# A change to a kernel

A Trainium2 kernel in Tile for eight cores. Each change is traced through the code before it is run; then its result is given, and at the end why.

## The inputs

From the reference program:

~~~python
D_MODEL = 1024
BATCH = 1
SEQ = 128
DEPTH = 1
DEC_BATCH = 1
DEC_SEQ = 2048
PAST_LEN = 256
GRID_W = 64
MIX_WIDTH = D_MODEL
POOL_WINDOWS = (2, 4, 8, 16)
POOL_WIDTH = MIX_WIDTH // 4
POOL_GROUP = POOL_WIDTH // len(POOL_WINDOWS)
ATTN_WIDTH = MIX_WIDTH - POOL_WIDTH
N_HEADS = 6
HEAD_DIM = ATTN_WIDTH // (2 * N_HEADS)
V_DIM = 2 * HEAD_DIM
IN_WIDTH = POOL_WIDTH + 3 * ATTN_WIDTH
N_EXPERTS = 16
CAPACITY_FACTOR = 2
D_EXPERT = D_MODEL
ROPE_BASE = 10000.0
EPS = 1e-6
Q_BLOCK = 128
kernel_name = "hybrid_pool_diffattn_ec_moe_diffusion_step"
_drawn_inputs = setup_float32
def setup_float32(seed: int = 0) -> dict:
    key = jax.random.key(0)
    ks = jax.random.split(key, 32)
    f32 = jnp.float32
    nrm = lambda k, shape, s: jax.random.normal(k, shape, f32) * s
    D = D_MODEL
    return {
        "x_prompt": nrm(ks[0], (BATCH, SEQ, D), 1.0),
        "x_sample": nrm(ks[1], (DEC_BATCH, DEC_SEQ, D), 1.0),
        "cache_k": nrm(ks[2], (DEC_BATCH, DEPTH, PAST_LEN, N_HEADS, 2, HEAD_DIM), 1.0),
        "cache_v": nrm(ks[3], (DEC_BATCH, DEPTH, PAST_LEN, N_HEADS, V_DIM), 1.0),
        "c": nrm(ks[4], (DEC_BATCH, D), 1.0),
        "c_ctx": nrm(ks[5], (D,), 1.0),
        "norm1_g": 1.0 + nrm(ks[6], (DEPTH, D), 0.02),
        "norm2_g": 1.0 + nrm(ks[7], (DEPTH, D), 0.02),
        "w_ada": nrm(ks[8], (DEPTH, D, 6 * D), 0.5 * D ** -0.5),
        "b_ada": nrm(ks[9], (DEPTH, 6 * D), 0.02),
        "w_in": nrm(ks[10], (DEPTH, D, IN_WIDTH), D ** -0.5),
        "q_norm_g": 1.0 + nrm(ks[11], (DEPTH, HEAD_DIM), 0.02),
        "k_norm_g": 1.0 + nrm(ks[12], (DEPTH, HEAD_DIM), 0.02),
        "lambda_q1": nrm(ks[13], (DEPTH, HEAD_DIM), 0.1),
        "lambda_k1": nrm(ks[14], (DEPTH, HEAD_DIM), 0.1),
        "lambda_q2": nrm(ks[15], (DEPTH, HEAD_DIM), 0.1),
        "lambda_k2": nrm(ks[16], (DEPTH, HEAD_DIM), 0.1),
        "subln_g": 1.0 + nrm(ks[17], (DEPTH, V_DIM), 0.02),
        "w_pool": nrm(ks[18], (DEPTH, len(POOL_WINDOWS), POOL_GROUP, POOL_GROUP), POOL_GROUP ** -0.5),
        "pool_scale": 1.0 + nrm(ks[19], (DEPTH, POOL_WIDTH), 0.1),
        "w_out": nrm(ks[20], (DEPTH, MIX_WIDTH, D), MIX_WIDTH ** -0.5),
        "w_router": nrm(ks[21], (DEPTH, D, N_EXPERTS), D ** -0.5),
        "w_gate": nrm(ks[22], (DEPTH, N_EXPERTS, D, D_EXPERT), D ** -0.5),
        "w_up": nrm(ks[23], (DEPTH, N_EXPERTS, D, D_EXPERT), D ** -0.5),
        "w_down": nrm(ks[24], (DEPTH, N_EXPERTS, D_EXPERT, D), D_EXPERT ** -0.5),
    }
def setup_float32(seed=0):
    import zlib
    import numpy as np
    out = dict(_drawn_inputs(seed))
    spreads = {}
    factors = {'cache_k': 6.348,
     'cache_v': 5.296,
     'norm1_g': 2.875,
     'norm2_g': 8.0,
     'q_norm_g': 8.0,
     'k_norm_g': 3.16,
     'lambda_q1': 8.0,
     'lambda_k1': 8.0,
     'lambda_q2': 8.0,
     'lambda_k2': 8.0,
     'subln_g': 8.0,
     'pool_scale': 4.328}
    for name, (base, spread) in spreads.items():
        noise = np.random.default_rng([zlib.crc32(name.encode()), seed]).standard_normal(out[name].shape)
        drawn = base * np.exp(spread * noise) if base else spread * noise
        out[name] = __import__('jax').numpy.asarray(drawn.astype(out[name].dtype))
    for name, factor in factors.items():
        out[name] = (out[name] * factor).astype(out[name].dtype)
    return out
def setup_inputs():
    return {k: jnp.asarray(v).astype(jnp.bfloat16) for k, v in setup_float32(0).items()}
~~~

## The kernel

This version passes the check below. Parts that the changes do not touch are left out, as marked.

~~~python
import math
import numpy as np
import concourse.bass as bass
from concourse import mybir
from concourse.libnrt import ArmIdentity, get_dma_mask_from_physical
from concourse.kernels.custom_comms.mesh import (
    tile_mesh_allgather_device,
    tile_mesh_reducescatter_device,
)
BF = mybir.dt.bfloat16
F16 = mybir.dt.float16
F32 = mybir.dt.float32
# ... lines 13 to 15 left out
OP = mybir.AluOpType
# ... lines 17 to 20 left out
NT = 272
# ... lines 22 to 30 left out
def _consts():
# ... lines 32 to 56 left out
    cs = np.zeros((8, 128, 2, NT), np.float32)
    cs[:, :, 0] = 1.0
    for r in range(8):
        for o in (0, 64):
            cs[r, o : o + 64, 0, :256] = np.cos(ang[r * 256 : r * 256 + 256]).T
            cs[r, o : o + 64, 1, :256] = np.sin(ang[r * 256 : r * 256 + 256]).T
    c["rope"] = cs.reshape(8, 128, 2 * NT)
# ... lines 64 to 76 left out
    for g, w in enumerate((2, 4, 8, 16)):
        ms = pool_mat(2048, w)
        mp = pool_mat(128, w)
        for r in range(8):
            own = np.arange(r * 256, r * 256 + 256)
            for cc in range(2):
                bands[r, g, :, cc, :] = ms[np.ix_(own, own[cc * 128 : cc * 128 + 128])].T
            pown = np.arange(r * 16, r * 16 + 16)
            bandc[r, g, 0:16, 256:272] = mp[np.ix_(pown, pown)].T
            ph = np.concatenate([np.arange(r * 16 - 8, r * 16), np.arange(r * 16 + 16, r * 16 + 24)])
            for k, s in enumerate(ph):
                if 0 <= s < 128:
                    bandc[r, g, 16 + k, 256:272] = mp[pown, s]
            sh = np.concatenate([np.arange(r * 256 - 8, r * 256), np.arange(r * 256 + 256, r * 256 + 264)])
            for k, s in enumerate(sh):
                if 0 <= s < 2048:
                    bandc[r, g, 32 + k, 0:256] = ms[own, s]
    c["bands"] = np.ascontiguousarray(bands.transpose(0, 2, 1, 3, 4)).reshape(8, 128, 2048)
    c["bandc"] = np.ascontiguousarray(bandc.transpose(0, 2, 1, 3)).reshape(8, 48, 4 * NT)
    p = np.arange(128)
    c["cand"] = np.stack([(p % 64).astype(np.int64) << s for s in (24, 18, 12, 6, 0)], 1).astype(np.int32)
    b1 = np.zeros((128, 128), np.float16)
    b1[:64, :64] = 1
    b1[64:, 64:] = 1
    c["blk1"] = b1
    sel = np.zeros((128, 2), np.float16)
    sel[0, 0] = 1
    sel[64, 1] = 1
    c["sel2"] = sel
    c["tri"] = (p[:, None] < p[None, :]).astype(np.float16)
    c["iota"] = np.broadcast_to(np.arange(256, dtype=np.float16)[None], (128, 256)).copy()
    tv = np.zeros((128, 17, 3), np.float32)
    for cc in range(16):
        tv[:, cc, 0] = p % 16
        tv[:, cc, 1] = ((cc % 2) * 1024 + (cc // 2) * 128 + p) // 16
        tv[:, cc, 2] = ((cc // 2) * 256 + (cc % 2) * 128 + p) // 16
    tv[:, 16, 0] = p % 16
    tv[:, 16, 1] = 128 + p // 16
    tv[:, 16, 2] = p // 16
    c["tokid"] = tv.reshape(128, 51)
    c["fsel"] = (p[:, None] % 16 == np.arange(16)[None]).astype(np.float16)
    c["sel2f"] = sel.astype(np.float32)
    c["ident32"] = np.eye(128, dtype=np.float32)
    return c
def kernel(tc, ins, outs):
    nc = tc.nc
    pid = nc.partition_id()
    V, S, P, G, Y = nc.vector, nc.scalar, nc.tensor, nc.gpsimd, nc.sync
    CN = {k: nc.inline_tensor(v, name="cst_" + k) for k, v in _consts().items()}
# ... lines 126 to 133 stand in the diff
    base = tc.alloc_tile_pool(name="base", bufs=1, side="left")
    def cload(name, shape, dt, pool=base, eng=None):
        t = pool.tile(shape, dt, name="t_" + name)
        (eng or Y).dma_start(out=t[:], in_=CN[name][:])
        return t
    kv = tc.alloc_tile_pool(name="kv", bufs=1, side="right")
    ph1 = tc.alloc_tile_pool(name="ph1", bufs=1, side="right")
    wk1 = tc.alloc_tile_pool(name="wk1", bufs=2, side="right")
    px_ = tc.alloc_tile_pool(name="pmix", bufs=1, side="left")
    xkp = tc.alloc_tile_pool(name="xkp", bufs=1, side="left")
    mo1 = tc.alloc_tile_pool(name="modp", bufs=1, side="left")
    cc2 = mo1.tile([128, 2, 8], BF, name="cc2")
    Y.dma_start(out=cc2[:, 0, :], in_=ins["c"][0, :].rearrange("(p j) -> p j", j=8))
    Y.dma_start(out=cc2[:, 1, :], in_=ins["c_ctx"][:].rearrange("(p j) -> p j", j=8))
    wada = mo1.tile([128, 8, 768], BF, name="wada")
    wav = ins["w_ada"][0].rearrange("(p j) n -> p j n", j=8)
    for q in range(2):
        Y.dma_start(out=wada[:, 4 * q : 4 * q + 4], in_=wav[:, 4 * q : 4 * q + 4])
    bada = mo1.tile([2, 768], BF, name="bada")
    S.dma_start(out=bada[:], in_=bcast(ins["b_ada"][0, :], 768, 2))
    xt = base.tile([128, 3, 1024], BF, name="xt")
    xs_in = ins["x_sample"][0]
    xp_in = ins["x_prompt"][0]
    cmat = base.tile([128, 3, 128], F16, name="cmat")
    S.dma_start(out=cmat[:], in_=CN["cmat"][:])
    S.dma_start(out=xt[:, 0:2, :], in_=xs_in[bass.ds(pid * 256, 256), :].rearrange("(c p) d -> p c d", p=128))
    S.dma_start(out=xt[0:16, 2, :], in_=xp_in[bass.ds(pid * 16, 16), :])
    G.dma_start(out=xt[16:24, 2, :], in_=xp_in[bass.ds(((pid + 7) % 8) * 16 + 8, 8), :])
    G.dma_start(out=xt[24:32, 2, :], in_=xp_in[bass.ds(((pid + 1) % 8) * 16, 8), :])
    G.dma_start(out=xt[32:40, 2, :], in_=xs_in[bass.ds(((pid + 7) % 8) * 256 + 248, 8), :])
    G.dma_start(out=xt[40:48, 2, :], in_=xs_in[bass.ds(((pid + 1) % 8) * 256, 8), :])
    ident = cmat[:, 0, :]
    blk4 = cmat[:, 1, :]
    rotT = cmat[:, 2, :]
    ident32 = cload("ident32", [128, 128], F32, base, S)
    rowt = ph1.tile([24, 128], BF, name="rowt")
    G.memset(rowt[:], 0.0)
    S.dma_start(out=rowt[0:8, :], in_=ins["norm1_g"][0, :].rearrange("(j p) -> j p", p=128))
    for k, nme in ((8, "q_norm_g"), (9, "k_norm_g")):
        S.dma_start(out=rowt[k : k + 1, :].rearrange("o (h d) -> o h d", h=2), in_=ins[nme][0:1, :].rearrange("o (h d) -> o h d", h=1).broadcast_to([1, 2, 64]))
    S.dma_start(out=rowt[10:11, :], in_=ins["subln_g"][0:1, :])
    S.dma_start(out=rowt[16:24, :], in_=ins["norm2_g"][0, :].rearrange("(j p) -> j p", p=128))
    S.dma_start(out=rowt[11:13, :], in_=ins["pool_scale"][0, :].rearrange("(j p) -> j p", p=128))
    win = ph1.tile([128, 8, 2560], BF, name="win")
    wiv = ins["w_in"][0].rearrange("(j p) n -> p j n", p=128)
    Y.dma_start(out=win[:, 0:4, 1024:1792], in_=wiv[:, 0:4, 1024:1792])
    Y.dma_start(out=win[:, 4:8, 1024:1792], in_=wiv[:, 4:8, 1024:1792])
    rope = ph1.tile([128, 2, NT], F32, name="rope")
    Y.dma_start(out=rope[:], in_=CN["rope"][bass.ds(pid, 1), :, :].rearrange("o p (a t) -> p (o a) t", a=2))
    Y.dma_start(out=win[:, :, 256:1024], in_=wiv[:, :, 256:1024])
    Y.dma_start(out=win[:, :, 1792:2560], in_=wiv[:, :, 1792:2560])
    Y.dma_start(out=win[:, :, 0:256], in_=wiv[:, :, 0:256])
# ... lines 186 to 195 left out
    ps = tc.alloc_tile_pool(name="ps1", bufs=2, space=bass.MemoryType.PSUM)
    modr = ph1.tile([16, 768], F32, name="modr")
    with tc.high_priority():
# ... lines 199 to 205 left out
        pm0 = ps.tile([128, 512], F32, name="z", bufs=4)
        pm1 = ps.tile([128, 512], F32, name="ssq")
# ... lines 208 to 212 left out
        tile_mesh_allgather_device(tc, modr[:], mrow[:], "R s f -> S (R s) f", replica_groups=ALL8)
# ... lines 214 to 220 left out
    for ch in range(3):
# ... lines 222 to 226 left out
    for ch in range(3):
# ... lines 228 to 232 left out
    for j in range(8):
        px = ps.tile([128, 512], F32, name="rot")
        for ch in range(3):
# ... lines 236 to 241 left out
    prow = ps.tile([128, 1024], BF, name="ssq")
# ... lines 243 to 251 left out
    pmc = ps.tile([128, 512], F32, name="ssq")
# ... lines 253 to 258 left out
    with tc.high_priority():
# ... lines 260 to 267 left out
        for E, a, b, s in ((G, 256, 288, 1), (V, 288, 304, 0)):
            bsc = [x.rearrange("p (j o) -> p j o", o=1).broadcast_to([128, 8, b - a]) for x in (s1[:, s, :], modf[:, s, 0:8])]
            E.tensor_tensor(xnT[:, :, a:b], xnT[:, :, a:b], bsc[0], OP.mult)
            E.tensor_tensor(hT[:, :, a:b], xnT[:, :, a:b], bsc[1], OP.add)
    Y.dma_start(out=modall[:].rearrange("r s f -> (r s) f"), in_=modr[:])
# ... lines 273 to 294 left out
    Y.dma_start(out=ck[:], in_=ins["cache_k"][0, 0].rearrange("(c p) h n d -> p c (h n d)", p=128))
    Y.dma_start(out=cv[:], in_=ins["cache_v"][0, 0].rearrange("(c p) h d -> p c (h d)", p=128))
# ... lines 297 to 308 left out
    Y.dma_start(out=KT[64:65], in_=CN["ones"][:, 0 : 96 * NT].rearrange("o (r i t) -> o r i t", r=8, i=12))
    Y.dma_start(out=KC[64:65], in_=CN["ones"][:, 0 : 12 * 256].rearrange("o (i t) -> o i t", i=12))
    for i, nme in enumerate(("lambda_q1", "lambda_k1", "lambda_q2", "lambda_k2")):
        Y.dma_start(out=lamv[:, i, :], in_=ins[nme][0:1, :])
    Y.dma_start(out=bands[:], in_=CN["bands"][bass.ds(pid, 1), :, :].rearrange("o p (g c t) -> p (o g) c t", g=4, c=2))
    Y.dma_start(out=bandc[:], in_=CN["bandc"][bass.ds(pid, 1), :, :].rearrange("o p (g t) -> p (o g) t", g=4))
    for g in range(4):
        o = 64 * (g % 2)
        Y.dma_start(out=wpb[o : o + 64, g // 2, o : o + 64], in_=ins["w_pool"][0, g])
# ... lines 318 to 324 left out
    def cache_k():
        for c in range(2):
            for q in range(2):
                pk = ps.tile([128, 1024], BF, name="z", bufs=4)
# ... lines 329 to 332 left out
    def qk_a(m):
        z = ps.tile([128, 512], F32, name="z", bufs=4)
# ... lines 335 to 339 left out
    def qk_b(m):
        z, sq = st[m]
        w = 1 if m >= 6 else 0
        pm = ps.tile([128, 512], F32, name="ssq")
# ... lines 344 to 352 left out
    def qk_c(m):
# ... lines 354 to 356 left out
        pr = ps.tile([128, 512], F32, name="rot")
# ... lines 358 to 363 left out
    def qk_chunks(ms, after={}):
# ... lines 365 to 373 left out
    def v_part(ch):
        n = NR[ch]
        a = ch * 128
        pv = ps.tile([128, 512], F32, name="z", bufs=4)
        for j in range(8):
            P.matmul(pv[:n], hT[:, j, a : a + n], win[:, j, 1792:2304], start=(j == 0), stop=(j == 7))
        pw = ps.tile([128, 512], F32, name="z", bufs=4)
# ... lines 381 to 421 left out
    with tc.collective(replica_groups=ALL8, shared_outs=[KT[0:64], VSf, VPf], sems=4) as cc:
        ik = []
        def send_k(g):
            hs = slice(6 * g, 6 * g + 6)
            ik.append(cc.remote_dma_broadcast_einops(KT[0:64, :, hs], kown[:, hs], remote_sem=cc.sems[g], repeat="R p h t -> S p R h t"))
        iv = []
        def send_v():
            v_part(1)
            iv.append(cc.remote_dma_broadcast_einops(VSf, vown[:].rearrange("p c h d -> p (c h d)"), remote_sem=cc.sems[2], repeat="R p f -> S p R f"))
# ... lines 431 to 433 left out
        ps.release()
        ps1 = tc.alloc_tile_pool(name="psA", bufs=1, space=bass.MemoryType.PSUM)
        ps2 = tc.alloc_tile_pool(name="psB", bufs=3, space=bass.MemoryType.PSUM)
        i2 = cc.remote_dma_broadcast_einops(VPf, vpo[:].rearrange("p h d -> p (h d)"), remote_sem=cc.sems[3], repeat="R p f -> S (R p) f")
        for g in range(2):
            cc.wait_inc(cc.sems[g], ik[g], acquire=[KT[0:64, :, 6 * g : 6 * g + 6]])
        p1 = pass1(0)
        for ch in range(3):
# ... lines 442 to 461 left out
        cc.wait_inc(cc.sems[2], iv[0], acquire=[VSf])
        cc.wait_inc(cc.sems[3], i2, acquire=[VPf])
# ... lines 464 to 467 left out
    scst = [
# ... lines 469 to 471 left out
        cload("tri", [128, 128], F16),
# ... lines 473 to 475 left out
    fsel = cload("fsel", [128, 16], F16)
# ... lines 477 to 486 left out
    w0 = tc.alloc_tile_pool(name="w0", bufs=1, side="left")
    W = {}
    wsrc = {"g": "w_gate", "u": "w_up", "d": "w_down"}
    def load_w(nm, pool, after=None):
        t = pool.tile([128, 8, 1024], BF, name="w" + nm)
        src = ins[wsrc[nm[0]]][0, int(nm[1])].rearrange("(j p) n -> p j n", p=128)
        for q in range(2):
            d = Y.dma_start(out=t[:, 4 * q : 4 * q + 4], in_=src[:, 4 * q : 4 * q + 4])
            if after is not None:
                sync_after(d, after)
        W[nm] = t
    def sync_after(d, after):
        tc.add_manual_dep(
            d.ins, after.ins.name,
            mybir.DependencyInfo(mybir.DependencyClass.Sync, mybir.DependencyReason.DATA),
            reason="keeps the DMA queues free for the exchange",
        )
# ... lines 504 to 510 left out
    def extra():
# ... lines 512 to 536 left out
        Y.dma_start(out=outs[2][0, 0].rearrange("t h n d -> t (h n) d"), in_=cko[:])
        cvo = pat.tile([128, 6, 128], BF, name="cvo")
        G.tensor_copy(cvo[:], VP[:, :, 0:128])
        Y.dma_start(out=outs[3][0, 0], in_=cvo[:])
# ... lines 541 to 615 left out
    def mod_rows(parts):
        t = pat.tile([16, 1024], F32, name="mbq")
        o = 0
        for r, lo, hi in parts:
            Y.dma_start(out=t[:, o : o + hi - lo], in_=bcast(modall[r, 1, lo:hi], hi - lo, 16))
# ... lines 621 to 630 left out
    def extra2():
        wt2 = pat.tile([128, 2, 1024], BF, name="mbq")
        Y.dma_start(out=wt2[:, 0], in_=ins["w_out"][0, bass.ds(pid * 128, 128), :])
# ... lines 634 to 657 left out
        G.tensor_tensor(rme[:, 1], rm[:], rme[:, 0], OP.subtract)
        with tc.collective(replica_groups=ALL8, shared_outs=[rlog[:]], sems=1) as cc:
            ir = cc.remote_dma_broadcast_einops(rlog[:], rme[:].rearrange("p k e -> p (k e)"), remote_sem=cc.sems[0], repeat="R p f -> S p R f")
            cc.wait_inc(cc.sems[0], ir, acquire=[rlog[:]])
        yield
        xT2 = pat.tile([128, 2, 1024], BF, name="mbq")
        for ch in range(2):
            pw = ps2.tile([128, 1024], BF, name="s1")
            for j in range(8):
                P.transpose(pw[:, j * 128 : j * 128 + 128], xt[:, ch, j * 128 : j * 128 + 128], identb2[:])
            V.tensor_copy(xT2[:, ch], pw[:])
            yield
            yield
        for ch in range(2):
            pm_ = ps2.tile([128, 512], F32, name="s1")
            for j in range(8):
                P.matmul(pm_[:, 0:32], xT2[:, ch, j * 128 : j * 128 + 128], wxh[:, j].rearrange("p k e -> p (k e)"), start=(j == 0), stop=(j == 7))
            V.tensor_copy(xlog[:, ch], pm_[:, 16:32])
            V.tensor_tensor(xlog[:, ch], xlog[:, ch], pm_[:, 0:16], OP.add)
            yield
        gm = mod_rows(((2, 512, 768), (3, 0, 768)))
        x1 = pat.tile([16, 1024], F32, name="x1q")
        for hf in range(2):
            cs = slice(hf * 512, hf * 512 + 512)
            pq = ps2.tile([128, 512], F32, name="s1")
            for j in range(8):
                P.matmul(pq[:16], mixT[:, j, 256:272], wout[:, j, cs], start=(j == 0), stop=(j == 7))
                if j == 3:
                    yield
            V.tensor_tensor(x1[:, cs], pq[:16], gm[:, cs], OP.mult)
            G.tensor_tensor(x1[:, cs], x1[:, cs], xt[:16, 2, cs], OP.add)
            yield
        scm = mod_rows(((5, 256, 768), (6, 0, 512)))
        G.tensor_scalar(scm[:], scm[:], 1.0, None, OP.add)
        G.tensor_tensor(scm[:], scm[:], g2b[0:16], OP.mult)
        sq = pat.tile([16, 1], F32, name="sq")
        yield
        yield
        S.activation(hb2[:], x1[:], AF.Square, accum_out=sq[:])
        S.activation(sq[:], sq[:], AF.Ln, scale=1.0 / 1024, bias=eps[:16])
        S.activation(sq[:], sq[:], AF.Exp, scale=-0.5)
# ... lines 699 to 706 stand in the diff
            P.transpose(tp[:, j * 16 : j * 16 + 16], x1[:, j * 128 : j * 128 + 128], ident32[:16, :16])
        x1T = pat.tile([128, 8, 16], F32, name="x1Tq")
        V.tensor_copy(x1T[:], tp[:, 0:128].rearrange("p (j q) -> p j q", q=16))
        yield
        V.scalar_tensor_tensor(x1[:], x1[:], sq[:], scm[:], OP.mult, OP.mult)
        shm = mod_rows(((4, 0, 768), (5, 0, 256)))
        hd = G.tensor_tensor(hb2[:], x1[:], shm[:], OP.add)
        yield
        lg = ps2.tile([128, 512], F32, name="s1")
        for j in range(8):
            P.matmul(lg[:16, 0:16], x1T[:, j, :], wr2[:, 1, j, :], start=(j == 0), stop=(j == 7))
        l2 = pat.tile([16, 16], F32, name="l2q")
        V.scalar_tensor_tensor(l2[:], lg[:16, 0:16], sq[:], cb[:16, 1, :], OP.mult, OP.add)
        nm2 = pat.tile([16, 1], F32, name="nm2q")
        V.tensor_reduce(nm2[:], l2[:], AX.X, OP.max, negate=True)
        sm2 = pat.tile([16, 1], F32, name="sm2q")
        S.activation(aff[:16, 2, :], l2[:], AF.Exp, bias=nm2[:], accum_out=sm2[:])
        yield
        V.reciprocal(sm2[:], sm2[:])
        V.tensor_scalar(aff[:16, 2, :], aff[:16, 2, :], sm2[:], None, OP.mult)
        yield
        tq = ps2.tile([128, 512], F32, name="s1")
        P.transpose(tq[0:16, 0:16], aff[:16, 2, :], ident32[:16, :16])
        V.tensor_copy(affT[:, 256:272], tq[0:16, 0:16])
        yield
        for j in range(8):
            sc = G.tensor_tensor(woutg[:, j, :], wout[:, j, :], mbs[:, 0, :], OP.mult)
            sync_after(sc, hd)
            yield
            yield
    def finish(h):
        Oh = O.pop(h)
        osb = at.tile([128, 2, 258], F32, name="osb", bufs=2)
        S.copy(osb[:, 0], Oh[0][:, 0:258])
        V.tensor_copy(osb[:, 1], Oh[1][:, 0:258])
        rc = at.tile([128, 2, 2], F32, name="rc")
        V.reciprocal(rc[:], osb[:].rearrange("p n (q d) -> p n q d", d=129)[:, :, :, 128])
        V.tensor_scalar(rc[:, 1, :], rc[:, 1, :], nlam[:], None, OP.mult)
        oc = at.tile([128, 2, 128], F32, name="oc")
        os_ = at.tile([128, 2], F32, name="os")
        oj = at.tile([128, 128], F32, name="oj")
        for qc in range(2):
            V.tensor_scalar(oc[:, qc], osb[:, 0, qc * 129 : qc * 129 + 128], rc[:, 0, qc : qc + 1], None, OP.mult)
            V.scalar_tensor_tensor(oc[:, qc], osb[:, 1, qc * 129 : qc * 129 + 128], rc[:, 1, qc : qc + 1], oc[:, qc], OP.mult, OP.add)
            S.activation(oj[:], oc[:, qc], AF.Square, accum_out=os_[:, qc : qc + 1])
        S.activation(os_[:], os_[:], AF.Ln, scale=1.0 / 128, bias=eps[:])
        S.activation(os_[:], os_[:], AF.Exp, scale=-0.5)
        on = at.tile([128, 2, 128], F16, name="on")
        for qc in range(2):
            V.tensor_scalar(on[:, qc], oc[:, qc], os_[:, qc : qc + 1], None, OP.mult)
        return on
    def finish_t(h, on):
        tp = ps2.tile([128, 1024], F16, name="s2")
        for qc in range(2):
            P.transpose(tp[:, qc * 128 : qc * 128 + 128], on[:, qc], ident)
        V.tensor_scalar(mixT[:, 2 + h, 0:256], tp[:, 0:256], slg, 1.0 - LAM0, OP.mult, OP.mult)
    ext = extra()
    ext2 = extra2()
    woutg = wout[:].bitcast(F16)
    hb2 = mid.tile([16, 1024], BF, name="hb2")
    Y.dma_start(out=wout[:], in_=ins["w_out"][0].rearrange("(j p) n -> p j n", p=128))
    Y.dma_start(out=g2b[:], in_=bcast(ins["norm2_g"][0, :], 1024))
    Y.dma_start(out=wrb[:], in_=ins["w_router"][0].rearrange("(j p) n -> p j n", p=128))
    def load_mod(t, s, pn):
        f = t[:].rearrange("p a b -> p (a b)")
        Y.dma_start(out=f[:, 0:256], in_=bcast(modall[2, s, 512:768], 256, pn))
        Y.dma_start(
            out=f[:, 256:4096].rearrange("p (r f) -> p r f", r=5),
            in_=modall[3:8, s, :].rearrange("(o r) f -> o r f", o=1).broadcast_to([pn, 5, 768]),
        )
    load_mod(mbs, 0, 128)
    def between(h):
        if h == 1:
# ... lines 780 to 789 stand in the diff
            for s in range(2):
                for j in range(8):
                    G.tensor_scalar(wr2[:, s, j, :], wrb[:, j, :], m2c[:, s, j : j + 1], None, OP.mult)
            wrf = at.tile([128, 8, 16], F32, name="wrf", bufs=1)
            G.tensor_copy(wrf[:], wrb[:])
            crow = at.tile([1, 2, 16], F32, name="crow", bufs=1)
            for s in range(2):
                pc = ps2.tile([128, 512], F32, name="s1")
                for j in range(8):
                    P.matmul(pc[0:1, 0:16], sh2c[:, s, j : j + 1], wrf[:, j, :], start=(j == 0), stop=(j == 7))
                V.tensor_copy(crow[:, s], pc[0:1, 0:16])
            pc = ps2.tile([128, 512], F32, name="s1")
            P.matmul(pc[:, 0:32], onesr[:], crow[:].rearrange("p s e -> p (s e)"), start=True, stop=True)
            V.tensor_copy(cb[:].rearrange("p s e -> p (s e)"), pc[:, 0:32])
    NEXT = (1, 1, 1, 1, 1, 2, 1, 2, 1, 2, 1, 2, 1, 2, 1, 1, 1, 1)
    nxt = iter(())
    done = None
    for g in range(110):
        if g < 108:
            if g % 18 == 0:
                for _ in nxt:
                    pass
                nxt = pass1(g // 18 + 1) if g < 90 else iter(())
            scores(g)
            for _ in range(NEXT[g % 18]):
                next(nxt, None)
        if g >= 6:
            next(ext, None)
        if g >= 48:
            next(ext2, None)
        if done and g % 18 == 8:
            finish_t(*done)
            between(done[0])
            done = None
        if g >= 2:
            values(g - 2)
            if (g - 2) % 18 == 17:
                done = ((g - 2) // 18, finish((g - 2) // 18))
    for _ in ext2:
        pass
    po = {}
    for ch in range(2):
# ... lines 832 to 834 left out
        for ch in range(2):
# ... lines 836 to 839 left out
        for ch in range(2):
            P.matmul(lg[:, ch, 0:32], mixT[:, j, ch * 128 : ch * 128 + 128], rlog[:, j, :], start=(j == 0 and ch == 0), stop=(j == 7), skip_group_check=True)
    for ch in range(2):
# ... lines 843 to 848 left out
    between(done[0])
# ... lines 850 to 854 left out
    x1p = tc.alloc_tile_pool(name="x1p", bufs=1, side="right")
    mbg = x1p.tile([16, 1024], F32, name="mbg")
    Y.dma_start(out=mbg[:, 0:256], in_=bcast(modall[6, 1, 512:768], 256, 16))
    Y.dma_start(out=mbg[:, 256:1024], in_=bcast(modall[7, 1, :], 768, 16))
    w1 = tc.alloc_tile_pool(name="w1", bufs=1, side="right")
# ... lines 860 to 863 left out
    with tc.collective(replica_groups=ALL8, shared_outs=[affall[:]], sems=1) as cc:
        xbs = []
        ssq = op.tile([128, 2, 2], F32, name="ssq", bufs=1)
        rsn = op.tile([128, 2], F32, name="rsn", bufs=1)
        for ch in range(2):
# ... lines 869 to 876 left out
                    S.activation(h2b[:, hf * 512 : hf * 512 + 512], po[ch, hf][:], AF.Square, accum_out=ssq[:, ch, hf : hf + 1])
        lx = op.tile([128, 2, 16], F32, name="lx", bufs=1)
        V.tensor_tensor(lx[:], lg[:, :, 0:16], xlog[:], OP.add)
        V.tensor_tensor(lx[:], lg[:, :, 16:32], lx[:], OP.add)
        V.tensor_tensor(rsn[:], ssq[:, :, 0], ssq[:, :, 1], OP.add)
        S.activation(rsn[:], rsn[:], AF.Ln, scale=1.0 / 1024, bias=eps[:])
        S.activation(rsn[:], rsn[:], AF.Exp, scale=-0.5)
        nm2 = op.tile([128, 2], F32, name="nm2", bufs=1)
        sm2 = op.tile([128, 2], F32, name="sm2", bufs=1)
        for ch in range(2):
            V.scalar_tensor_tensor(lx[:, ch], lx[:, ch], rsn[:, ch : ch + 1], cb[:, 0, :], OP.mult, OP.add)
        V.tensor_reduce(nm2[:], lx[:], AX.X, OP.max, negate=True)
        for ch in range(2):
            S.activation(aff[:, ch, :], lx[:, ch], AF.Exp, bias=nm2[:, ch : ch + 1], accum_out=sm2[:, ch : ch + 1])
        V.reciprocal(sm2[:], sm2[:])
        tq = ps2.tile([128, 512], F32, name="s2")
        for ch in range(2):
            V.tensor_scalar(aff[:, ch, :], aff[:, ch, :], sm2[:, ch : ch + 1], None, OP.mult)
            P.transpose(tq[0:16, ch * 128 : ch * 128 + 128], aff[:, ch, :], ident32[:])
        at_ = V.tensor_copy(affT[:, 0:256], tq[0:16, 0:256])
        i4 = cc.remote_dma_broadcast_einops(affall[:], affT[:], remote_sem=cc.sems[0], repeat="R e t -> S R e t")
        for ch in range(2):
            tm = op.tile([128, 1024], F32, name="tm")
            x1b = x1p.tile([128, 1024], BF, name="x1b", bufs=2)
            for hf in range(2):
                cs = slice(hf * 512, hf * 512 + 512)
                tt = V.scalar_tensor_tensor(tm[:, cs], po[ch, hf][:], rsn[:, ch : ch + 1], mbs[:, 2, cs], OP.mult, OP.mult)
                sync_after(tt, at_)
                S.copy(x1b[:, cs], po[ch, hf][:])
                (V if hf else G).tensor_tensor(hb[ch][:, cs], tm[:, cs], mbs[:, 1, cs], OP.add)
            xbs.append(x1b)
        cc.wait_inc(cc.sems[0], i4, acquire=[affall[:]])
    ps2.release()
    ps1.release()
    op.release()
    wo.release()
    bcp = tc.alloc_tile_pool(name="bcp", bufs=1, side="left")
    bc = bcp.tile([128, 8, 256], F32, name="bc")
    bp = bcp.tile([2, 8, 16], F32, name="bp")
    for e in range(2):
        row = affall[:, bass.ds(pid * 2 + e, 1), :]
# ... lines 918 to 925 stand in the diff
        for ch, t in enumerate((hb[0][:], hb[1][:], hb2[:])):
            ih.append(cc.remote_dma_broadcast_einops(h2v[ch], t, remote_sem=cc.sems[ch], repeat="R p d -> S (R p) d"))
            if ch == 0:
                sync_after(cc.last_trigger, bpd)
        for ch in range(3):
            cc.wait_inc(cc.sems[ch], ih[ch], acquire=[h2v[ch]])
    ps = tc.alloc_tile_pool(name="ps4", bufs=1, space=bass.MemoryType.PSUM)
    cand, sel2, sel2f, tri, iot, tok = scst
    blk1 = scst2
    ones = sl.tile([128, 128], F16, name="ones")
    V.memset(ones[:], 1.0)
    thr = sl.tile([128, 1], I32, name="thr")
    bas = sl.tile([128, 1], I32, name="bas")
    V.memset(bas[:], 0)
    msk = sl.tile([128, 2048], F16, name="msk")
    SPL = 1088
    cnt = sl.tile([128, 1], F32, name="cnt")
    gef = sl.tile([128, 1], F16, name="gef")
    stp = sl.tile([128, 1], I32, name="stp")
    bcf = bc[:].rearrange("p r t -> p (r t)")
    pg = ps.tile([128, 512], F32, name="pgate")
    cn2 = sl.tile([128, 1], F32, name="cn2")
    nxt = sl.tile([128, 1], I32, name="nxt")
    V.tensor_tensor(thr[:], bas[:], cand[:, 0:1], OP.bitwise_or)
    for it, sft in enumerate((24, 18, 12, 6, 0)):
        V.tensor_scalar(msk[:, 0:SPL], bcf[:, 0:SPL], thr[:].bitcast(F32), None, OP.is_ge)
        S.activation(msk[:, 0:SPL], msk[:, 0:SPL], AF.Identity, accum_out=cn2[:])
        V.tensor_scalar(msk[:, SPL:], bcf[:, SPL:], thr[:].bitcast(F32), 0.0, OP.is_ge, OP.add, accum_out=cnt[:])
        if it < 4:
            V.tensor_tensor(nxt[:], bas[:], cand[:, it + 1 : it + 2], OP.bitwise_or)
        gi = V.tensor_scalar(gef[:], cnt[:], cn2[:], 255.5, OP.add, OP.is_ge)
        pn = ps.tile([128, 512], F32, name="pn")
        P.matmul(pn[:, 0:1], blk1[:], gef[:], start=True, stop=True)
        V.tensor_scalar(stp[:], pn[:, 0:1], -1.0, float(1 << sft), OP.add, OP.mult)
        if it < 4:
            V.tensor_tensor(thr[:], nxt[:], stp[:], OP.bitwise_or)
        V.tensor_tensor(bas[:], bas[:], stp[:], OP.bitwise_or)
        for c in range(4 * it, min(4 * it + 4, 17)):
            if c < 16:
                mm = P.matmul(pg[:, 2 * c : 2 * c + 2], bcf[:, c * 128 : c * 128 + 128], sel2f[:], start=True, stop=True)
            else:
                mm = P.matmul(pg[:, 32:34], bp[:].rearrange("p r t -> p (r t)"), ident32[0:2, 0:2], start=True, stop=True)
            sync_after(mm, gi)
# ... lines 969 to 974 left out
    V.max(m8[:, 0:8], bpf)
    V.match_replace(rep[:], m8[:, 0:8], bpf, -1.0)
    V.max(m8[:, 8:16], rep[:])
    mkp = sl.tile([2, 128], F16, name="mkp")
    V.tensor_scalar(mkp[:], bpf, m8[:, 15:16], None, OP.is_ge)
    pm = ps.tile([128, 512], F32, name="pm")
    for c in range(16):
        P.matmul(pm[:, 2 * c : 2 * c + 2], msk[:, c * 128 : c * 128 + 128], sel2[:], start=True, stop=True)
    P.matmul(pm[:, 32:34], mkp[:], ident[0:2, 0:2], start=True, stop=True)
    mt = sl.tile([128, 2, 17], F16, name="mt")
    V.tensor_copy(mt[:].rearrange("p e c -> p c e"), pm[:, 0:34].rearrange("p (c e) -> p c e", e=2))
    mtf = mt[:].rearrange("p e c -> p (e c)")
    pp1 = ps.tile([128, 512], F32, name="pp1")
    P.matmul(pp1[:, 0:34], tri[:], mtf, start=True, stop=True)
    pp2 = ps.tile([128, 512], F32, name="pp2")
    P.matmul(pp2[:, 0:34], ones[:], mtf, start=True, stop=True)
    tot = sl.tile([128, 2, 17], F32, name="tot")
    V.tensor_copy(tot[:].rearrange("p e c -> p (e c)"), pp2[:, 0:34])
    cum = sl.tile([128, 2, 17], F32, name="cum")
    on1 = sl.tile([128, 17], F32, name="on1")
    V.memset(on1[:], 1.0)
    V.memset(cum[:], 0.0)
    for e in range(2):
        V.tensor_tensor_scan(cum[:, e, 0:16], on1[:, 0:16], tot[:, e, 0:16], 0.0, OP.mult, OP.add)
    V.tensor_tensor(cum[:, :, 0:16], cum[:, :, 0:16], tot[:, :, 0:16], OP.subtract)
    pos = sl.tile([128, 2, 17], F32, name="pos")
    posf = pos[:].rearrange("p e c -> p (e c)")
    V.scalar_tensor_tensor(posf, pp1[:, 0:34], 1.0, cum[:].rearrange("p e c -> p (e c)"), OP.add, OP.add)
    V.tensor_tensor(posf, posf, mtf, OP.mult)
    V.tensor_scalar(posf, posf, -1.0, None, OP.add)
    vals = sl.tile([128, 2, 17, 5], BF, name="vals")
    glo = sl.tile([128, 2, 17], F32, name="glo")
    for e in range(2):
        G.tensor_copy(vals[:, e, :, 0:3], tok[:].rearrange("p (c k) -> p c k", k=3))
    G.tensor_copy(vals[:, :, :, 3], atk[:])
    G.tensor_tensor(glo[:], atk[:], vals[:, :, :, 3], OP.subtract)
    G.tensor_copy(vals[:, :, :, 4], glo[:])
    gidx = sl.tile([128, 6], I32, name="gidx")
    yidx = sl.tile([128, 6], I32, name="yidx")
    gat = sl.tile([128, 6], F32, name="gat")
    gtm = sl.tile([128, 6, 5], F32, name="gtm")
# ... lines 1016 to 1027 stand in the diff
            else:
                P.matmul(pr[0:16, 10:15], o1[:, 0:16], vals[:, e, c, :], start=False, stop=True, skip_group_check=True)
        k = slice(3 * e, 3 * e + 3)
        V.tensor_copy(gtm[:, 3 * e : 3 * e + 2, :], pr[:, 0:10].rearrange("p (k f) -> p k f", f=5))
        V.tensor_copy(gtm[0:16, 3 * e + 2, :], pr[0:16, 10:15])
        V.scalar_tensor_tensor(gidx[:, k], gtm[:, k, 1], 16.0, gtm[:, k, 0], OP.mult, OP.add)
        V.scalar_tensor_tensor(yidx[:, k], gtm[:, k, 2], 16.0, gtm[:, k, 0], OP.mult, OP.add)
        V.tensor_tensor(gat[:, k], gtm[:, k, 3], gtm[:, k, 4], OP.add)
        for kk, n, a in CK[e]:
            xg = sl.tile([128, 1024], BF, name="xg", bufs=5)
            xgs[kk] = xg
            gd = G.indirect_dma_start(
                out=xg[:n], out_offset=None, in_=h2all[:, :],
                in_offset=bass.IndirectOffsetOnAxis(ap=gidx[:n, kk : kk + 1].bitcast(U32), axis=0),
            )
    ps.release()
    for nm in ("d0", "g1", "u1", "d1"):
        load_w(nm, w1, after=gd)
    ex = tc.alloc_tile_pool(name="ex", bufs=2, side="left")
    psx = tc.alloc_tile_pool(name="ps5", bufs=2, space=bass.MemoryType.PSUM)
    hids = []
    xeTs = []
    def turn(e):
        xeT = ex.tile([128, 8, NT], BF, name="xeT")
        xeTs.append(xeT)
        for k, n, a in CK[e]:
            xg = xgs[k]
            for q in range(2):
                tp = psx.tile([128, 4, 256], BF, name="tp")
                for kk in range(4):
                    j = 4 * q + kk
                    P.transpose(tp[:, kk, 0:n], xg[:n, j * 128 : j * 128 + 128], identb2[:n, :n])
                V.tensor_copy(xeT[:, 4 * q : 4 * q + 4, a : a + n], tp[:, :, 0:n])
    def hidden(e):
        xeT = xeTs[e]
        hid = ex.tile([128, 8, NT], BF, name="hid")
        hids.append(hid)
        for f in range(8):
            pg = psx.tile([128, 512], F32, name="pg")
            pu = psx.tile([128, 512], F32, name="pu")
            for wt, t in ((W["g%d" % e], pg), (W["u%d" % e], pu)):
                for j in range(8):
                    P.matmul(t[:, 0:NT], wt[:, j, f * 128 : f * 128 + 128], xeT[:, j, :], start=(j == 0), stop=(j == 7))
            sg = ex.tile([128, NT], F32, name="sg")
            S.activation(sg[:], pg[:, 0:NT], AF.Silu)
# ... lines 1073 to 1086 stand in the diff
            )
            last[q, k] = sd
            if n == 128:
                if k % 3 == 0:
                    tc.declare_no_dep(sd.ins, last[q, k + 1].ins, reason="an expert's slots name distinct rows")
# ... lines 1092 to 1103 stand in the diff
        f = t[:].rearrange("p a b -> p (a b)")
        return [f[:, i * 4096 : i * 4096 + 4096].rearrange("p (r f) -> p r f", r=8) for i in range(n)]
    rcv = halves(w0.tile([128, 8, 1024], BF, name="wg0"), 2) + halves(w1.tile([128, 8, 1024], BF, name="wu0"), 2)
    rcp = x1p.tile([128, 1024], BF, name="h2b", bufs=2)
# ... lines 1108 to 1130 stand in the diff
            r = arm.logical % 8
            chip = int(arm) - int(arm) % 8
            peers = [ident_of[chip + k] for k in range(8)]
            root = [k for k in peers if k.logical % 8 == 0][0]
            masks = [get_dma_mask_from_physical(int(k) % 128, int(root) % 128) for k in peers]
            m = masks[int(arm) % 8]
# ... lines 1137 to 1163 stand in the diff
            fold_send(q)
    psx.release()
    ex.release()
    sl.release()
    bcp.release()
    w0.release()
    mid.release()
    px_.release()
    base.release()
    w1.release()
    x1p.release()
~~~

## The check

Each version is built for the chip and then run in the instruction-level simulator with its race detector on. The run must end, and the outputs must be finite and agree with the reference within bounds. A version can fail by a data race, a semaphore race, a deadlock, NaN or inf, wrong values, a read of memory that it has not written, or a refusal by the build. The simulator fills memory that was never written with NaN and refuses most reads of bytes that still belong to an earlier tile. Tile gives a tile its slot at its first write; tiles of one tag take their slots in the order in which the code first writes them, while other ready work may be reordered; a deadlock over slots is found when the kernel is built.

## Change 1, to the kernel above

~~~diff
--- before.py
+++ after.py
@@ -126,8 +126,8 @@
     modall = nc.dram_tensor("modall", [8, 2, 768], F32)
     h2all = nc.dram_tensor("h2all", [8 * NT, 1024], BF)
     affall = nc.dram_tensor("affall", [8, 16, NT], F32)
-    yds = [nc.dram_tensor("yds%d" % h, [2048, 256], BF) for h in range(4)]
-    ydp = [nc.dram_tensor("ydp%d" % h, [128, 256], BF) for h in range(4)]
+    yds = [nc.dram_tensor("yds%d" % h, [2048, 512], BF) for h in range(2)]
+    ydp = [nc.dram_tensor("ydp%d" % h, [128, 512], BF) for h in range(2)]
     def bcast(ap1d, n, parts=128):
         return ap1d.rearrange("(o n) -> o n", o=1).broadcast_to([parts, n])
     S.preload_act_table_set("natural_log_exp_and_others")
@@ -699,8 +699,8 @@
         x1b = pat.tile([16, 12, 128], F16, name="kp")
         x1b = x1b[:].rearrange("p a b -> p (a b)").bitcast(BF)[:, 0:1024]
         G.tensor_copy(x1b, x1[:])
-        for q in range(4):
-            Y.dma_start(out=ydp[q][bass.ds(pid * 16, 16), :], in_=x1b[:, q * 256 : q * 256 + 256])
+        for q in range(2):
+            Y.dma_start(out=ydp[q][bass.ds(pid * 16, 16), :], in_=x1b[:, q * 512 : q * 512 + 512])
         yield
         tp = ps2.tile([128, 512], F32, name="s1")
         for j in range(8):
@@ -780,10 +780,10 @@
             zt = mid.tile([128, 512], BF, name="zt")
             V.tensor_scalar(zt[:, 0:256].bitcast(I32), mixT[:, 2, 0:256].bitcast(I32), 0, None, OP.bitwise_and)
             G.tensor_copy(zt[:, 256:512], zt[:, 0:256])
-            zb = zt[:].rearrange("p (o f) -> p o f", o=1).broadcast_to([128, 8, 512])
-            for q in range(4):
-                Y.dma_start(out=yds[q][:].rearrange("(p a) d -> p (a d)", p=128).rearrange("p (o f) -> p o f", o=8), in_=zb)
-                Y.dma_start(out=ydp[q][:, :], in_=zt[:, 0:256])
+            zb = zt[:].rearrange("p (o f) -> p o f", o=1).broadcast_to([128, 16, 512])
+            for q in range(2):
+                Y.dma_start(out=yds[q][:].rearrange("(p a) d -> p (a d)", p=128).rearrange("p (o f) -> p o f", o=16), in_=zb)
+                Y.dma_start(out=ydp[q][:, :], in_=zt[:])
         if h == 0:
             V.scalar_tensor_tensor(mbs[:, 2, :], mbs[:, 2, :], 1.0, g2b[:], OP.add, OP.mult)
         if h == 1:
@@ -918,8 +918,8 @@
         bcd = (Y if e else S).dma_start(out=bc[64 * e : 64 * e + 64], in_=row[:, :, 0:256].rearrange("r o t -> o r t").broadcast_to([64, 8, 256]))
     bpd = Y.dma_start(out=bp[:], in_=affall[:, bass.ds(pid * 2, 2), 256:272].rearrange("r e t -> e r t"))
     for ch in range(2):
-        for q in range(4):
-            Y.dma_start(out=yds[q][bass.ds(pid * 256 + ch * 128, 128), :], in_=xbs[ch][:, q * 256 : q * 256 + 256])
+        for q in range(2):
+            Y.dma_start(out=yds[q][bass.ds(pid * 256 + ch * 128, 128), :], in_=xbs[ch][:, q * 512 : q * 512 + 512])
     sl = tc.alloc_tile_pool(name="sel", bufs=1, side="left")
     with tc.collective(replica_groups=ALL8, shared_outs=h2v, sems=3) as cc:
         ih = []
@@ -1016,12 +1016,15 @@
     G.memset(gtm[:], 0.0)
     CK = [((3 * e, 128, 0), (3 * e + 1, 128, 128), (3 * e + 2, 16, 256)) for e in range(2)]
     xgs = {}
+    dm = ps.tile([128, 512], F32, name="dm")
     for e in range(2):
         pr = ps.tile([128, 512], F32, name="pr%d" % e)
         for c in range(17):
             ns = 256 if c < 16 else 16
             o1 = sl.tile([128, 256], F16, name="o1", bufs=3)
             V.tensor_scalar(o1[:, 0:ns], iot[:, 0:ns], pos[:, e, c : c + 1], None, OP.is_equal)
+            if c < 16 and (e or c >= 9):
+                P.matmul(dm[:, 0:256], tri[:], o1[:], start=True, stop=True)
             if c < 16:
                 for hf in range(2):
                     P.matmul(pr[:, 5 * hf : 5 * hf + 5], o1[:, hf * 128 : hf * 128 + 128], vals[:, e, c, :], start=(c == 0 and hf == 0), stop=(c == 15), skip_group_check=True)
@@ -1073,14 +1076,14 @@
             V.tensor_tensor(hid[:, f, :], sg[:], pu[:, 0:NT], OP.mult)
     last = {}
     def down(e, q, between=None):
-        cs = slice(q * 256, q * 256 + 256)
+        cs = slice(q * 512, q * 512 + 512)
         for x, (k, n, a) in enumerate(CK[e][::-1]):
-            yb = ex.tile([128, 256], BF, name="yb", bufs=12)
+            yb = ex.tile([128, 512], BF, name="yb", bufs=6)
             gb = mbs[:, 3] if n == 128 else mbg[:]
             py = psx.tile([128, 512], F32, name="py")
             for f in range(8):
-                P.matmul(py[:n, 0:256], hids[e][:, f, a : a + n], W["d%d" % e][:, f, cs], start=(f == 0), stop=(f == 7))
-            V.scalar_tensor_tensor(yb[:n], py[:n, 0:256], gat[:n, k : k + 1], gb[:n, cs], OP.mult, OP.mult)
+                P.matmul(py[:n], hids[e][:, f, a : a + n], W["d%d" % e][:, f, cs], start=(f == 0), stop=(f == 7))
+            V.scalar_tensor_tensor(yb[:n], py[:n], gat[:n, k : k + 1], gb[:n, cs], OP.mult, OP.mult)
             sd = G.indirect_dma_start(
                 out=(yds if n == 128 else ydp)[q][:, :], out_offset=bass.IndirectOffsetOnAxis(ap=yidx[:n, k : k + 1].bitcast(U32), axis=0),
                 in_=yb[:n], in_offset=None, compute_op=OP.add,
@@ -1092,12 +1095,12 @@
                 if e == 1:
                     for k0 in (0, 1):
                         sync_after(sd, last[q, k0])
-            if x == 1 and between:
-                between()
+            if between:
+                between(x)
     turn(0)
     hidden(0)
     turn(1)
-    for q in range(4):
+    for q in range(2):
         down(0, q)
     hidden(1)
     def halves(t, n):
@@ -1108,23 +1111,25 @@
     fall = halves(w1.tile([128, 8, 1024], BF, name="wg1"), 2) + halves(w1.tile([128, 8, 1024], BF, name="wu1"), 2)
     falp = x1p.tile([128, 1024], BF, name="h2b", bufs=2)
     incs = {}
-    def cq(q, n=1):
-        return slice(q * 256, q * 256 + 256 * n)
     def a2a(cc, q, sem):
-        i0 = cc.remote_dma_broadcast_einops(rcv[q], yds[q][:].rearrange("(q two) d -> q (two d)", two=2), remote_sem=sem, rearrange="R (S p) f -> S p R f")
+        h, t = q // 2, q % 2
+        i0 = cc.remote_dma_broadcast_einops(rcv[q], yds[h][:].rearrange("(q two) d -> q two d", two=2)[:, t, :], remote_sem=sem, rearrange="R (S p) f -> S p R f")
         for k0 in (3, 4):
-            sync_after(cc.last_trigger, last[q, k0])
-        i1 = cc.remote_dma_broadcast_einops(rcp[:, cq(q)], ydp[q][:], remote_sem=sem, rearrange="R (S p) f -> S (R p) f")
-        incs[q] = i0 + i1
+            sync_after(cc.last_trigger, last[h, k0])
+        incs[q] = i0
+        if t == 0:
+            incs[q] += cc.remote_dma_broadcast_einops(rcp[:, h * 512 : h * 512 + 512], ydp[h][:], remote_sem=sem, rearrange="R (S p) f -> S (R p) f")
     def fold(q):
         pa_ = psx.tile([128, 512], F32, name="pu" if q % 2 else "pg")
         for R in range(8):
             P.matmul(pa_[:], identb2[:], rcv[q][:, R, :], start=(R == 0), stop=(R == 7))
         V.tensor_copy(fall[q][:, 0, 0:256], pa_[:, 0:256])
         S.copy(fall[q][:, 0, 256:512], pa_[:, 256:512])
-        pc_ = psx.tile([128, 512], F32, name="py")
-        P.matmul(pc_[0:16, 0:256], fsel[:], rcp[:, cq(q)], start=True, stop=True)
-        V.tensor_copy(falp[0:16, cq(q)], pc_[0:16, 0:256])
+        if q % 2 == 0:
+            hs = slice(q * 256, q * 256 + 512)
+            pc_ = psx.tile([128, 512], F32, name="py")
+            P.matmul(pc_[0:16], fsel[:], rcp[:, hs], start=True, stop=True)
+            V.tensor_copy(falp[0:16, hs], pc_[0:16])
     ident_of = [ArmIdentity(k, n=512) for k in range(512)]
     def send0(cc, q, sem):
         for arm in tc.SwitchCoreId([mybir.EngineType.Pool], n=512):
@@ -1137,27 +1142,28 @@
             kw = dict(remote_sem=sem, pid=root.pa.pnc, routing_id=root.pa.rid, dma_engine_mask=m)
             if r:
                 cc.remote_dma(fall[q][:, r, :], fall[q][:, 0, :], **kw)
-                if q == 3:
+                if q == 2:
                     cc.remote_dma(falp[16 * r : 16 * r + 16, :], falp[0:16, :], **kw)
             else:
-                cc.wait_inc(sem, (1 + (q == 3)) * sum(bin(x).count("1") for k, x in zip(peers, masks) if k.logical % 8), acquire=[fall[q]] + ([falp[:]] if q == 3 else []))
+                cc.wait_inc(sem, (1 + (q == 2)) * sum(bin(x).count("1") for k, x in zip(peers, masks) if k.logical % 8), acquire=[fall[q]] + ([falp[:]] if q == 2 else []))
     def store(q):
         with tc.If(pid == 0):
-            for two in range(2):
-                Y.dma_start(
-                    out=outs[1][0].rearrange("(r p two) d -> two p r d", r=8, two=2)[two][:, :, cq(q)],
-                    in_=fall[q][:, :, two * 256 : two * 256 + 256],
-                )
-            if q == 3:
+            h, t = q // 2, q % 2
+            Y.dma_start(out=outs[1][0].rearrange("(r p two) d -> two p r d", r=8, two=2)[t][:, :, h * 512 : h * 512 + 512], in_=fall[q])
+            if q == 2:
                 Y.dma_start(out=outs[0][0], in_=falp[:])
     with tc.collective(replica_groups=ALL8, shared_outs=rcv + [rcp[:], falp[:]] + fall, sems=8) as cc:
         def fold_send(q):
-            cc.wait_inc(cc.sems[q], incs[q], acquire=[rcv[q], rcp[:, cq(q)]])
+            cc.wait_inc(cc.sems[q], incs[q], acquire=[rcv[q]] + ([rcp[:, q * 256 : q * 256 + 512]] if q % 2 == 0 else []))
             fold(q)
             send0(cc, q, cc.sems[4 + q])
             store(q)
-        for q in range(4):
-            down(1, q, (lambda: a2a(cc, q - 1, cc.sems[q - 1])) if q else None)
+        def early(x):
+            if x < 2:
+                a2a(cc, x, cc.sems[x])
+        down(1, 0)
+        down(1, 1, early)
+        a2a(cc, 2, cc.sems[2])
         fold_send(0)
         a2a(cc, 3, cc.sems[3])
         for q in range(1, 4):
~~~

### Trace

1. The hunks, in the diff's order.
 - `yds`, `ydp`: four DRAM tensors of 256 columns become two of 512.
 - `x1b` store to `ydp`: two pieces of 512 columns.
 - Zero fill: `zb` becomes [128, 16, 512], and `ydp` takes all of `zt`.
 - `xbs` store to `yds`: two pieces of 512.
 - New PSUM tile `dm` in `ps4`, written by added matmuls.
 - `down`: `cs` of 512, `yb` [128, 512] with 6 buffers, a full-bank `py`, and `between(x)` after each chunk.
 - `down(0, q)` runs for two q.
 - `a2a`, `fold`, `send0`, `store`: q now means column half h = q // 2 and token parity t = q % 2. The prompt part moves with even q, and `falp` goes out at q = 2.
 - The driver uses `early(x)`, with new places for `a2a` 0, 1 and 2.

2. Zero fill. `yds[q]` is [2048, 512]. "(p a) d -> p (a d)" with p = 128 gives a = 16 and rows of 8192. "(o f)" with o = 16 gives f = 512, which matches `zb`. Is `zt` fully written now that `ydp` reads columns 256 to 511? `G.tensor_copy(zt[:, 256:512], zt[:, 0:256])` writes them. The destination of `zt[:]` is [128, 512]. All rows of both tensors are filled.

3. Row stores. `x1b` has 12*128 = 1536 fp16 elements cut to 1024 bf16, so pieces 0:512 and 512:1024 fit. `xbs[ch]` is [128, 1024]: the pieces fit, and rows pid*256 + ch*128 reach at most 1792 + 128 + 127 = 2047. Does the fill still precede the `x1b` store? Head 1 sets `done` at g = 37, so `between(1)` runs at g = 44, while `ext2` starts at g = 48. Program order is fill then store, and both name the same DRAM tensor, so the dependency is tracked.

4. `dm`. The tags seen in `ps4` are pgate, pn, pm, pp1, pp2, pr0 and pr1, each one bank with bufs=1: seven. With `dm` there are eight, and 8 x 2 KiB fills a partition exactly. The omitted lines 969 to 974 cannot be read; the printed lines total eight. `ps2` and `ps1` are released before this pool.

5. The added matmul: `tri[:]` is [128, 128] F16, `o1[:]` is [128, 256] F16, and the output is 256 fp32 columns in one bank. Could it read unwritten columns of `o1`? It runs only for c < 16, where ns = 256 and `V.tensor_scalar(o1[:, 0:ns], ...)` writes all of them. For e = 0 it runs for c = 9 to 15, for e = 1 for c = 0 to 15. It sits between matmuls of the open `pr` group. Its start flag clears written-bits in its own 2 KiB bank only, as the Trainium skill's PSUM page says, and `pr0` and `pr1` are other banks. No engine reads `dm`, so no value depends on it. `o1` has three slots, and the new reader is a further access that the slot's release waits for.

6. `down`. `yb` takes 6 x 1024 = 6144 bytes per partition, as 12 x 512 did. `py[:n]` is 512 fp32, one bank. The `ps5` tags tp, pg, pu and py, two buffers each, make 8 banks (`tp` is 4*256*2 = 2048 bytes). `W["d%d" % e][:, f, cs]` and `gb[:n, cs]` are in range for q = 0, 1. Chunks come in order k = 3e+2, 3e+1, 3e; when k = 3e is reached, `last[q, k + 1]` exists. `yb` reuse: down(0,0) and down(0,1) use six slots, and down(1,0) needs the first ones back. Their releases wait only on earlier scatters, whose inputs do not depend on later tiles, so no cycle forms.

7. Scatter order. Experts 0 and 1 may add to the same rows. `sync_after(sd, last[q, k0])` for k0 in (0, 1) still orders each expert 1 scatter behind both expert 0 scatters of its half. The pair excused by `declare_no_dep` is one expert's k = 3e and 3e+1, which hold distinct slots and so distinct rows. Do both finish before the send reads `yds[h]`? `sync_after(cc.last_trigger, last[h, k0])` for 3 and 4 is placed in every `a2a`, both parities included. The waits name completions, not queue order. `ydp[h]` has its expert 1 writer k = 3e+2 = 5 traced before the send, an ordinary tracked read.

8. Driver. down(1,0) sets `last[0, 3..5]`. During down(1,1), `early(0)` after x = 0 calls `a2a` 0 and `early(1)` after x = 1 calls `a2a` 1; both use h = 0, already complete in the trace. x = 2 does nothing. `a2a` 2 then uses `last[1, 3]` and `last[1, 4]`, both set. `fold_send(0)`, `a2a` 3, then `fold_send` 1 to 3. Each send precedes its fold in program order, and no key is missing.

9. Shapes of the exchange. `yds[h]` viewed "(q two) d -> q two d" at t is [1024, 512] with row step 1024 elements; "R (S p) f" gives S = 8, p = 128. `rcv[q]` is [128, 8, 512]. Row p of destination S is token S*256 + 2p + t. `ydp[h]` is [128, 512] into `rcp[:, h*512 : h*512 + 512]`, 8 x 16 rows. Is a strided source legal? The inner run is 512 contiguous elements and only the leading dimension is split, so the pattern is expressible.

10. Semaphores. `incs[0]` and `incs[2]` hold both transfers; `incs[1]` and `incs[3]` hold one. `fold_send(q)` acquires `rcp` 0:512 at q = 0 and 512:1024 at q = 2, exactly what t == 0 sends. Each of sems 0 to 7 serves one q, so no other q's increments can meet a wait.

11. Fold and output. `falp[0:16]` gets 0:512 in `fold(0)` and 512:1024 in `fold(2)`. `send0` at q = 2 follows both, so every column is written. The root waits (1 + 1) times the bit count at q = 2 and once otherwise, matching one or two `remote_dma` calls per peer. `store`: "(r p two) d"[t] with columns h*512 gives [128, 8, 512], the shape of `fall[q]`, token r*256 + 2p + t. That agrees with step 9. `falp` is stored at q = 2, after its wait. Every printed use of `cq` is gone.

12. Weighing. The riskiest new access is `a2a` 1, which reads `yds[0]` in a separate send from the middle of down(1,1); `sync_after(cc.last_trigger, last[h, k0])` closes it. The closest resource is `ps4` at eight banks of eight. No fault was found in the printed lines, so a pass is the forecast; the residual doubt is the strided source in the exchange helper and the unseen lines beside `ps4`.

Verdict before the run: it passes the check (chance of passing: 88 in 100).

### Result

The version passed the check.

## Why change 1 passed

A near version read memory that it had not written, or went out of bounds:

~~~text
concourse.bass_interp.WorkerFailure: Worker process crashed during simulation: 1 (exit code 1), 2 (exit code 1), 3 (exit code 1), 4 (exit code 1), 5 (exit code 1), 6 (exit code 1), 7 (exit code 1), 8 (exit code 1)
Worker 1 raised RuntimeError: Attempt to read data for sbuf tensor o1_3150 (id: 403) accessed memory that's potentially conflicting with
- o1_3135 (line 1024, id: 400)
(The other workers' errors are in this exception's `raised`, and on stderr.)
~~~

From that version to this one:

~~~diff
--- before.py
+++ after.py
@@ -1024,5 +1024,5 @@
             o1 = sl.tile([128, 256], F16, name="o1", bufs=3)
             V.tensor_scalar(o1[:, 0:ns], iot[:, 0:ns], pos[:, e, c : c + 1], None, OP.is_equal)
-            if e or c >= 9:
+            if c < 16 and (e or c >= 9):
                 P.matmul(dm[:, 0:256], tri[:], o1[:], start=True, stop=True)
             if c < 16:
~~~

The weakest spot is the added read of `o1`. Its producer, `V.tensor_scalar(o1[:, 0:ns], ...)`, writes `ns = 256 if c < 16 else 16` columns, while `P.matmul(dm[:, 0:256], tri[:], o1[:], start=True, stop=True)` reads all 256. The condition `if c < 16 and (e or c >= 9)` admits only trips where every column was written: c = 9 to 15 for e = 0, and c = 0 to 15 for e = 1.

The near version had `if e or c >= 9`, which also admits c = 16. There only columns 0 to 15 are fresh. With `bufs=3`, columns 16 to 255 of the slot still hold the tile of c = 13. The message names such a pair: the read of `o1_3150` (id 403) meets `o1_3135` (id 400), three tiles earlier, as three slots give. That this is c = 16 of e = 0 is likely; the message prints no trip. The rule, that most reads of bytes that still belong to an earlier tile are refused, comes from the check's text; the message shows this read refused.

At c = 16 the existing matmul reads only `o1[:, 0:16]`, so it needs no guard. No printed line reads `dm`, so stale columns would reach no printed output; on a chip, not run.

The trace in hindsight. The forecast was right. Step 5 decided it: it asked whether unwritten columns of `o1` could be read and closed that with c < 16 and ns = 256, the very term the near version lacked.

Step 7 is false in "orders each expert 1 scatter behind both expert 0 scatters of its half". The loop `for k0 in (0, 1)` stands under `n == 128`, so it covers k = 3 and 4 only; k = 5 has n = 16 and writes `ydp`, where no printed explicit edge names k = 2.

Step 4's eight banks rested partly on left-out lines; the build settles that they fit. Step 9 called the strided source "expressible" without the helper in view; the run settles it for the simulator.

To carry over. When a matmul is added that reads a whole tile inside a loop whose last trip writes only part of it, check that the matmul's condition leaves that trip out, since a reused slot still holds an earlier tile's columns.
